# A change to a kernel

A Trainium2 kernel in raw Bass. Each change is traced through the code before it is run; then its result is given, and at the end why.

## The inputs

From the reference program:

~~~python
D_MODEL = 1024
BATCH = 1
SEQ = 1024
DEPTH = 1
CHUNK = 64
Q_BLOCK = 128
MIX_WIDTH = D_MODEL
MLA_HEADS = 4
QK_NOPE_DIM = 128
QK_ROPE_DIM = 64
V_HEAD_DIM = 128
Q_LORA_RANK = 256
KV_LORA_RANK = 128
MLA_WIDTH = MLA_HEADS * V_HEAD_DIM
POOL_WIDTH = MIX_WIDTH - MLA_WIDTH
POOL_WINDOWS = (2, 4, 8, 16)
POOL_GROUPS = len(POOL_WINDOWS)
POOL_GROUP_DIM = POOL_WIDTH // POOL_GROUPS
IN_COLS = Q_LORA_RANK + KV_LORA_RANK + QK_ROPE_DIM + POOL_WIDTH
D_FF = ((8 * D_MODEL + 3 * 256 - 1) // (3 * 256)) * 256
ROPE_THETA = 10000.0
EPS = 1e-6
SM_SCALE = (QK_NOPE_DIM + QK_ROPE_DIM) ** -0.5
N_MOD = 6
kernel_name = "hybrid_mla_pool_adaln_block"
_drawn_inputs = setup_inputs
def setup_inputs(seed: int = 0) -> dict:
    key = jax.random.key(seed)
    ks = jax.random.split(key, 24)
    f32 = jnp.float32
    nrm = lambda k, shape, s: jax.random.normal(k, shape, f32) * s
    gain = lambda k, shape: 1.0 + 0.05 * jax.random.normal(k, shape, f32)
    x = jax.random.normal(ks[0], (BATCH, SEQ, D_MODEL), f32)
    c = jax.random.normal(ks[1], (BATCH, D_MODEL), f32)
    offset = jax.random.randint(ks[2], (BATCH, 1), 0, 8192, dtype=jnp.int32)
    positions = offset + jnp.arange(SEQ, dtype=jnp.int32)[None, :]
    return {
        "x": x,
        "c": c,
        "positions": positions,
        "w_ada": nrm(ks[3], (DEPTH, D_MODEL, N_MOD * D_MODEL), 0.5 * D_MODEL ** -0.5),
        "b_ada": nrm(ks[4], (DEPTH, N_MOD * D_MODEL), 0.02),
        "g_mix": gain(ks[5], (DEPTH, D_MODEL)),
        "w_in": nrm(ks[6], (DEPTH, D_MODEL, IN_COLS), D_MODEL ** -0.5),
        "g_q": gain(ks[7], (DEPTH, Q_LORA_RANK)),
        "g_kv": gain(ks[8], (DEPTH, KV_LORA_RANK)),
        "w_uq": nrm(ks[9], (DEPTH, Q_LORA_RANK, MLA_HEADS, QK_NOPE_DIM + QK_ROPE_DIM), Q_LORA_RANK ** -0.5),
        "w_uk": nrm(ks[10], (DEPTH, KV_LORA_RANK, MLA_HEADS, QK_NOPE_DIM), KV_LORA_RANK ** -0.5),
        "w_uv": nrm(ks[11], (DEPTH, KV_LORA_RANK, MLA_HEADS, V_HEAD_DIM), KV_LORA_RANK ** -0.5),
        "w_pool": nrm(ks[12], (DEPTH, POOL_GROUPS, POOL_GROUP_DIM, POOL_GROUP_DIM), POOL_GROUP_DIM ** -0.5),
        "pool_scale": gain(ks[13], (DEPTH, POOL_WIDTH)),
        "w_o": nrm(ks[14], (DEPTH, MIX_WIDTH, D_MODEL), MIX_WIDTH ** -0.5),
        "g_ffn": gain(ks[15], (DEPTH, D_MODEL)),
        "w_gate": nrm(ks[16], (DEPTH, D_MODEL, D_FF), D_MODEL ** -0.5),
        "w_up": nrm(ks[17], (DEPTH, D_MODEL, D_FF), D_MODEL ** -0.5),
        "w_down": nrm(ks[18], (DEPTH, D_FF, D_MODEL), D_FF ** -0.5),
        "g_final": gain(ks[19], (D_MODEL,)),
    }
def setup_inputs(seed=0):
    import zlib
    import numpy as np
    out = dict(_drawn_inputs(seed))
    spreads = {}
    factors = {'g_mix': 5.294,
     'g_q': 8.0,
     'g_kv': 8.0,
     'w_uk': 2.846,
     'pool_scale': 5.703,
     'g_ffn': 3.862}
    for name, (base, spread) in spreads.items():
        noise = np.random.default_rng([zlib.crc32(name.encode()), seed]).standard_normal(out[name].shape)
        drawn = base * np.exp(spread * noise) if base else spread * noise
        out[name] = __import__('jax').numpy.asarray(drawn.astype(out[name].dtype))
    for name, factor in factors.items():
        out[name] = (out[name] * factor).astype(out[name].dtype)
    return out
~~~

## The kernel

This version passes the check below. Parts that the changes do not touch are left out, as marked.

~~~python
from contextlib import ExitStack
import numpy as np
import concourse.bass as bass
from concourse import mybir
ALU = mybir.AluOpType
ACT = mybir.ActivationFunctionType
AX = mybir.AxisListType
F32 = mybir.dt.float32
F32R = mybir.dt.float32r
BF16 = mybir.dt.bfloat16
I32 = mybir.dt.int32
P = 128
SEQ = 1024
D = 1024
KT = D // P
NT = SEQ // P
HALF = 512
HEADS = 4
NOPE = 128
ROPE = 64
RH = ROPE // 2
QR = 256
LAT = 128
VD = 128
TM = QR + LAT + ROPE
TMW = TM + ROPE
# ... lines 27 to 31 left out
NC = FT // 2
HK = KT // 2
EPS = 1e-6
SCALE = float((NOPE + ROPE) ** -0.5)
MASKED = -float(2.0 ** 100)
HI, LO = 0, 1
# ... lines 38 to 40 left out
N_ROWS = 48 + 8 + 8 + 4
ROW_MIX, ROW_FFN, ROW_POOL = 48, 56, 64
# ... lines 43 to 51 left out
def hybrid_block(nc, x, c, positions, w_ada, b_ada, g_mix, w_in, g_q, g_kv, w_uq, w_uk, w_uv,
# ... lines 53 to 57 left out
    def at(name, kb, shape, dt=F32):
        return nc.alloc_sbuf_tensor_at(name, shape, dt, offset=base + int(kb * KB))
    def sem(name):
        return enter(nc.semaphore(name))
    X = at("X", 0, [P, NT, D])
# ... lines 63 to 69 left out
    WP = at("WP", 24.5, [P, 2, GROUPS, P], F32R)
# ... lines 71 to 77 stand in the diff
    QS = at("QS", 64, [P, HEADS, SEQ], F32R)
    WTM = at("WTM", 96, [P, 2, KT, TM], F32R)
    WTMraw = at("WTMraw", 110, [P, KT, TM])
# ... lines 81 to 83 left out
    WUVraw = at("WUVraw", 122, [P, HEADS, VD])
    WU = at("WU", 124, [P, 2, 2, KT, P], F32R)
    WUraw = at("WUraw", 124, [P, 2, 2, KT, P])
    ADAS = at("ADAS", 124, [P, 4, 4, HALF])
# ... lines 88 to 94 left out
    TMO = at("TMO", 156, [P, NT, TMW])
    JUNK = at("JUNK", 188, [P, SEQ])
    ACC = at("ACC", 172, [P, 2, HALF])
# ... lines 98 to 102 left out
    GQ = at("GQ", 194, [P, QR])
    GKV = at("GKV", 195, [P, LAT])
    ROWS = at("ROWS", 195.5, [P, P])
    ANG = at("ANG", 176, [P, NT, RH])
# ... lines 107 to 113 stand in the diff
    WO0raw = at("WO0raw", 140, [P, KT, HALF])
# ... lines 115 to 122 left out
    JUNK2 = at("JUNK2", 180, [P, SEQ])
# ... lines 124 to 153 left out
    IDENT = at("IDENT", 196, [P, P])
    ONES = at("ONES", 196.5, [P, P])
# ... lines 156 to 158 left out
    def small(name, n, dt=F32):
        nonlocal o
        t = at(name, o, [P, n], dt)
        o += (4 * n + 31) // 32 * 32 / KB
        return t
# ... lines 164 to 169 stand in the diff
    POSI = small("POSI", NT, I32)
    POSF = small("POSF", NT)
    FREQ = small("FREQ", RH)
    INV = small("INV", 16)
    SS = small("SS", 16)
    VAR = small("VAR", 16)
    RS = small("RS", 16)
# ... lines 177 to 179 left out
    NEGM = small("NEGM", 32)
    SUM = small("SUM", 32)
# ... lines 182 to 185 left out
    SS4 = small("SS4", 4)
    RS3 = small("RS3", NT)
    assert o <= 199.8
    GT1 = at("GT1", 199.8125, [P, D])
    GT2 = at("GT2", 203.8125, [P, D])
# ... lines 191 to 197 stand in the diff
        qr_done qr_raw qr_rot qr_dup qr_T qr_hi qr_lo qn_done qn_hi qn_lo ql_done ql_hi ql_lo
# ... lines 199 to 201 left out
        tw_in tw_sum tw_out a11_out a22_out s_out a12_out""".split()
# ... lines 203 to 209 stand in the diff
    wu_in = [sem(f"wu_in{i}") for i in range(2)]
    wo_in = [sem(f"wo_in{i}") for i in range(4)]
    B = {}
    def counted_on(name, of, so_far):
        S[name], B[name] = S[of], so_far
    counted_on("d_hi", "lt_hi", NT)
    counted_on("d_ready", "lt_lo", NT)
# ... lines 217 to 229 stand in the diff
    counted_on("w12next_hi", "wuv_hi", 1)
    counted_on("w12next_ready", "wp_ready", 1)
    counted_on("xd_in", "wtm1", 16)
# ... lines 233 to 239 stand in the diff
    win_d = w_in.rearrange("l (k p) n -> p (l k) n", p=P)
# ... lines 241 to 244 left out
    hs_d = nc.dram_tensor("h_scratch", (7, NC, P, HALF), F32, kind="Internal").ap()
# ... lines 246 to 258 stand in the diff
        return ap.rearrange("p a b -> p (a b)")
    def tok(t):
        return slice(t * P, (t + 1) * P)
    def half(i):
        return slice(i * HALF, (i + 1) * HALF)
# ... lines 264 to 270 left out
    GORDER = list(range(GROUPS - 1, -1, -1))
# ... lines 272 to 314 left out
    @block.sync
# ... lines 316 to 348 stand in the diff
        sp.dma_start(GKV[:], g_kv.rearrange("l n -> (l n)").partition_broadcast(P)).then_inc(S["gkv_in"], 16)
        sp.wait_ge(S["gt_zero"], 1)
        sp.dma_start(GT1[0:1, :], b_ada[:, 2 * D:3 * D]).then_inc(S["gt_in"], 16)
# ... lines 352 to 368 stand in the diff
        load_wu(3)
        sp.wait_ge(S["acc_done"], 8)
        sp.dma_start(WUQraw[:], wuq_d).then_inc(S["wuq_in"], 16)
        sp.dma_start(WUKraw[:], w_uk.rearrange("l c h d -> c (l h) d")).then_inc(S["wuk_in"], 16)
        sp.wait_ge(S["ql_done"], 8)
        for i in range(4):
            sp.dma_start(WO0raw[:, 2 * i:2 * i + 2, :], wo_d[:, 2 * i:2 * i + 2, half(0)]).then_inc(wo_in[i], 16)
        for q in range(N_MOD):
            if q >= 4:
                sp.wait_ge(S["mod_step"], B["mod_step"] + q - 3)
            ch, t = 6 + q // KT, q % KT
            sp.dma_start(MODRING[q % 4][:], ada_d[:, t, ch * HALF:(ch + 1) * HALF]).then_inc(mod_in[q % 4], 16)
        for n_, tiles in ((4, (7, 6, 3, 2)), (NT, (5, 4))):
# ... lines 382 to 385 left out
        for k in WO1_ORDER:
            sp.dma_start(WOraw[1][k], wo_d[:, k, half(1)]).then_inc(wo_in[k % 4], 16)
# ... lines 388 to 442 left out
        for n in range(NC):
            last = n == NC - 1
# ... lines 445 to 522 left out
    def _(pool):
        steps = 0
        def then(ins):
            nonlocal steps
            steps += 1
            ins.then_inc(S["pool_step"], 1)
            pool.wait_ge(S["pool_step"], steps)
        then(pool.memset(IDENT[:], 0.0))
        then(pool.affine_select(out=IDENT[:], in_=IDENT[:], compare_op=ALU.not_equal, fill=1.0, base=0,
                                pattern=[[-1, P]], channel_multiplier=1))
# ... lines 533 to 538 left out
        pool.memset(ONES[:], 1.0).then_inc(S["pool_const"], 1)
        pool.memset(GT1[:], 0.0).then_inc(S["gt_zero"], 1)
        for i in range(4):
# ... lines 542 to 556 stand in the diff
        for table, trig in ((0, COS), (1, SIN)):
# ... lines 558 to 560 left out
        both = TMO[:, :, QR + LAT:TMW].rearrange("p t (c a d) -> p t c a d", c=2, a=2)
        def twice(ap):
            return ap.rearrange("p t (o d) -> p t o d", o=1).broadcast_to([P, NT, 2, RH])
# ... lines 564 to 570 stand in the diff
        pool.tensor_scalar(flat(WP[:, HI]), flat(WPraw[:]), 1.0, 0.0, ALU.mult, ALU.add).then_inc(S["wp_hi"], 1)
        pool.wait_ge(S["wuv_in"], 16)
        pool.tensor_scalar(flat(WUV[:, HI]), flat(WUVraw[:]), 1.0, 0.0, ALU.mult, ALU.add).then_inc(S["wuv_hi"], 1)
# ... lines 574 to 602 left out
        for q in range(N_MOD):
            ch, t = divmod(q, KT)
# ... lines 605 to 668 left out
        for pair in range(1, NC):
# ... lines 670 to 676 left out
        def gated_in(j, part, c_, t):
            then(pool.tensor_tensor(part[:, j, :], part[:, j, :], GT2[:, half(c_)], ALU.mult))
            pool.tensor_tensor(XD[t][:, half(c_)], XD[t][:, half(c_)], part[:, j, :], ALU.add).then_inc(S["xd_part"], 1)
        pool.wait_ge(S["gt_ready"], 4)
# ... lines 681 to 691 left out
        for j in range(4):
            pool.wait_ge(S["ss3"], B["ss3"] + 4 + j + 1)
            pool.tensor_tensor(XD[4 + j][:, half(1)], XD[4 + j][:, half(1)], GT1[:, half(1)], ALU.mult).then_inc(S["xd_gain"], 1)
    @block.scalar
# ... lines 696 to 736 stand in the diff
                act.wait_ge(S["u_done"], 2 * i + hf + 1)
                act.activation(U[:, g, PADW + hf * HALF:PADW + (hf + 1) * HALF], PS[:, hf, :], ACT.Copy).then_inc(S["u_out"], 1)
        def lt_hi(t):
            act.wait_ge(S["lt_T"], t + 1)
            b = 2 + t % 4
            act.activation(LT[:, :, HI, tok(t)], PS[:, b, 0:3 * P].rearrange("p (k n) -> p k n", k=3), ACT.Copy)
            act.activation(KRT[:, HI, tok(t)], PS[:, b, 3 * P:], ACT.Copy).then_inc(S["lt_hi"], 1)
        def pooled_hi(i):
            g = GORDER[i]
            act.wait_ge(S["pooled"], i + 1)
# ... lines 747 to 752 stand in the diff
# ... lines 753 to 756 left out
        act.activation(WUQ[:, HI].rearrange("p k h d -> p (k h d)"), WUQraw[:].rearrange("p k h d -> p (k h d)"),
                       ACT.Copy).then_inc(S["wuq_hi"], 1)
        u_out(3)
        act.wait_ge(S["wukT"], 1)
        act.activation(WUK[:, HI].rearrange("p h c -> p (h c)"), PS[:, 6, :], ACT.Copy).then_inc(S["wuk_hi"], 1)
        for i, t in enumerate(BLOCKS):
            act.wait_ge(S["qr_done"], i + 1)
            act.activation(QRAW[:, t].rearrange("p h d -> p (h d)"), PS[:, 2 + i % 2, 0:HEADS * ROPE], ACT.Copy).then_inc(S["qr_raw"], 1)
            if i % 2 == 1:
                pooled_hi(i // 2)
        def pm_y(m):
            g, hf = GORDER[m // 2], m % 2
            act.wait_ge(S["pm_done"], m + 1)
            act.activation(HTf[:, 4 + g, half(hf)], PS[:, m % 2, :], ACT.Copy,
                           scale=COLS[:, ROW_POOL + g:ROW_POOL + g + 1]).then_inc(S["pm_y"], 1)
        def ql_hi(i):
            hf, h = 1 - i // 4, i % 4
# ... lines 774 to 794 left out
        def softmax_exp(n_, b, h):
# ... lines 796 to 800 left out
            act.activation(PR[:, h, 0:(b + 1) * P], flat(PS[:, sl:sl + 2, :])[:, 0:(b + 1) * P], ACT.Exp,
                           scale=SCALE, bias=NEGM[:, m:m + 1], accum_out=SUM[:, m:m + 1]).then_inc(S["exp_done"], 1)
# ... lines 803 to 824 left out
        def pm_hi(i):
            g, hf = GORDER[i // 2], i % 2
# ... lines 827 to 861 left out
        def modulate2(t):
            act.wait_ge(S["t2"], t + 1)
            act.wait_ge(S["modcols"], 2)
            for k in range(KT):
                bank = 4 + 2 * (t % 2) + k // 4
                out_ = HBf[:, k // HK, 2, k % HK, tok(t)] if t < 4 else HTf[:, k, tok(t)]
                last = act.activation(out_, PS[:, bank, (k % 4) * P:(k % 4 + 1) * P], ACT.Identity,
                                      scale=G2[:, k:k + 1], bias=MOD[:, 16 + k:17 + k])
# ... lines 870 to 966 left out
        for n in range(1, NC):
            last = n == NC - 1
# ... lines 969 to 1021 left out
        for j in range(4):
            act.wait_ge(S["xd_part"], B["xd_part"] + 8 + j + 1)
            act.wait_ge(S["ss3"], B["ss3"] + 4 + j)
            squares3(XD[4 + j][:, half(1)], HALF, SS4[:, j:j + 1])
        for j in range(4):
            act.wait_ge(S["xd_rest"], B["xd_rest"] + 4 + j + 1)
            act.wait_ge(S["ss3"], B["ss3"] + 8 + j)
# ... lines 1029 to 1031 left out
            act.activation(XD[4 + j][:, half(1)], XD[4 + j][:, half(1)], ACT.Copy, scale=RS3[:, 4 + j:5 + j]).then_inc(S["fin_act"], 1)
    @block.vector
    def _(dve):
        steps = 0
        def then(ins):
            nonlocal steps
            steps += 1
            ins.then_inc(S["dve_step"], 1)
            dve.wait_ge(S["dve_step"], steps)
        def inverse_root(res, ss, cols, width, done):
# ... lines 1042 to 1048 stand in the diff
            then(dve.tensor_scalar(r.bitcast(I32), ri, -1.0, RSQRT_MAGIC, ALU.mult, ALU.add))
            for step in range(3):
                if cols == 1:
                    then(dve.tensor_scalar(rt, r, r, VHALF[:], ALU.mult, ALU.mult))
                else:
                    then(dve.tensor_tensor(rt, r, r, ALU.mult))
                    then(dve.scalar_tensor_tensor(rt, rt, -0.5, v, ALU.mult, ALU.mult))
                ins = dve.scalar_tensor_tensor(r, rt, 1.5, r, ALU.add, ALU.mult)
                if step < 2:
                    then(ins)
            ins.then_inc(done, 1)
        def accumulate(j):
            buf, s, v = ada_piece(j)
            o_, kh = divmod(j, 2)
            ch = DVE_CHUNKS[o_]
            dve.wait_ge(s, v)
            gate_sum = ch in (4, 5, 10, 11)
            if gate_sum:
                dve.wait_ge(S["gt_in"], 16 if ch < 6 else 32)
                acc = (GT1 if ch < 6 else GT2)[:, half(ch % 2)]
            else:
                acc = ACC[:, ch % 2]
                if kh == 0 and o_ >= 2:
                    dve.wait_ge(S["colsum"], o_ - 1)
            for t in range(4):
                cs = CS[:, 4 * kh + t:4 * kh + t + 1]
                if not gate_sum and kh == 0 and t == 0:
                    ins = dve.tensor_scalar(acc, buf[:, t, :], cs, None, ALU.mult)
                else:
                    ins = dve.scalar_tensor_tensor(acc, buf[:, t, :], cs, acc, ALU.mult, ALU.add)
                if t < 3:
                    then(ins)
            ins.then_inc(S["acc_done"], 1)
            dve.wait_ge(S["acc_done"], j + 1)
        def xn1(t):
# ... lines 1084 to 1091 stand in the diff
        for t in range(NT):
            ins = dve.tensor_scalar(ANG[:, t, :], FREQ[:], POSF[:, t:t + 1], None, ALU.mult)
        then(ins)
        for turns in (4096.0, 1.0):
            then(dve.tensor_scalar(TURN[:], ANG[:], float(1 / (2 * np.pi * turns)), ROUND_MAGIC, ALU.mult, ALU.add))
            then(dve.tensor_scalar(TURN[:], TURN[:], -ROUND_MAGIC, None, ALU.add))
            for part in two_pi_parts():
# ... lines 1099 to 1134 stand in the diff
        def gate(n_):
            dve.wait_ge(S["colsum"], (3, 4, 9, 10)[n_])
# ... lines 1137 to 1142 stand in the diff
        dve.wait_ge(S["sin_ready"], 1)
        then(dve.tensor_tensor(COS[:], SHALF[:], SHALF[:], ALU.mult))
        then(dve.tensor_scalar(COS[:], COS[:], -2.0, 1.0, ALU.mult, ALU.add))
        then(dve.tensor_tensor(SIN[:], SQUART[:], SQUART[:], ALU.mult))
# ... lines 1147 to 1165 stand in the diff
            dve.wait_ge(S["lt_hi"], t + 1)
            b = 2 + t % 4
            dve.tensor_tensor(LT[:, :, LO, tok(t)], PS[:, b, 0:3 * P].rearrange("p (k n) -> p k n", k=3),
                              LT[:, :, HI, tok(t)].bitcast(F32), ALU.subtract)
            lo(KRT[:, LO, tok(t)], PS[:, b, 3 * P:], KRT[:, HI, tok(t)], S["lt_lo"])
        def pooled(i):
# ... lines 1172 to 1174 left out
            dve.scalar_tensor_tensor(U[:, g, PADW:], sums, 1.0 / 2 ** (g + 1), U[:, g, PADW:],
                                     ALU.mult, ALU.subtract).then_inc(S["pooled"], 1)
        lt_lo(0)
# ... lines 1178 to 1184 stand in the diff
        dve.wait_ge(S["wuv_hi"], 1)
        lo(flat(WUV[:, LO]), flat(WUVraw[:]), flat(WUV[:, HI]), S["wuv_ready"])
        accumulate(7)
        pooled(0)
        for t in range(4, NT):
# ... lines 1190 to 1197 stand in the diff
        pooled(2)
        def pool_lo(i):
            g = GORDER[i]
            dve.wait_ge(S["pool_hi"], i + 1)
            lo(UR[:, g, PADW:], U[:, g, PADW:], POOLHI[:, g], S["pool_lo"])
# ... lines 1203 to 1205 left out
        dve.wait_ge(S["wuk_hi"], 1)
# ... lines 1207 to 1212 stand in the diff
            lo(HT[:, LO, 4 + g, half(hf)], HTf[:, 4 + g, half(hf)], HT[:, HI, 4 + g, half(hf)], S["pm_lo"])
        def ql_lo(i):
            hf, h = 1 - i // 4, i % 4
# ... lines 1216 to 1466 left out
        for pair in range(1, NC):
            last = pair == NC - 1
# ... lines 1469 to 1520 left out
            dve.tensor_tensor(XD[t][:, half(c_)], XD[t][:, half(c_)], DTMP[:, j % 2, :], ALU.add).then_inc(S["xd_rest"], 1)
# ... lines 1522 to 1529 left out
        for j in range(4):
            rest(4, j, 4 + j, 0)
            dve.wait_ge(S["ss3"], B["ss3"] + 8 + j + 1)
# ... lines 1533 to 1538 left out
    def _(pe):
# ... lines 1540 to 1545 left out
        def col_sum(o_):
            ch = DVE_CHUNKS[o_]
# ... lines 1548 to 1601 stand in the diff
                        ).then_inc(S["u_done"], 1)
        def turn_latents(t):
# ... lines 1604 to 1606 left out
                pe.wait_ge(S["lt_lo"], t - 3)
# ... lines 1608 to 1625 stand in the diff
        pe.wait_ge(S["wuq_ready"], 1)
        pe.wait_ge(S["lt_lo"], NT)
        for i, t in enumerate(BLOCKS):
            if i >= 2:
                pe.wait_ge(S["qr_raw"], i - 1)
            product(PS[:, 2 + i % 2, 0:HEADS * ROPE].rearrange("p (h d) -> p h d", h=HEADS),
                    [(LT[:, k, a, tok(t)], WUQ[:, b, k, :, NOPE:]) for k in range(2) for a, b in PASSES]).then_inc(S["qr_done"], 1)
# ... lines 1633 to 1635 left out
        for m in range(2 * GROUPS):
            g, hf = GORDER[m // 2], m % 2
# ... lines 1638 to 1642 left out
        def q_nope(i):
            hf, h = 1 - i // 4, i % 4
            if i == 0:
                pe.wait_ge(S["wuk_ready"], 1)
            if i >= 2:
                pe.wait_ge(S["qn_lo"], i - 1)
            product(PS[:, 4 + i % 2, :], [(WUQ[:, a, k, h, 0:NOPE], LT[:, k, b, half(hf)]) for k in range(2) for a, b in PASSES]
                    ).then_inc(S["qn_done"], 1)
# ... lines 1651 to 1656 stand in the diff
        def turn_rope(i):
# ... lines 1658 to 1660 left out
                pe.wait_ge(S["qr_lo"], i - 1)
# ... lines 1662 to 1667 stand in the diff
# ... lines 1668 to 1771 left out
        def stage(n, p, m):
# ... lines 1773 to 1802 left out
            for z, (l, r) in enumerate(terms):
                ins = pe.matmul(PS[:, bank, :], l, r, start=fresh and z == 0, stop=z == len(terms) - 1,
                                skip_group_check=not fresh)
# ... lines 1806 to 1859 left out
~~~

## The check

Each version is built for the chip and then run in the instruction-level simulator with its race detector on. The run must end, and the outputs must be finite and agree with the reference within bounds. A version can fail by a data race, a semaphore race, a deadlock, NaN or inf, wrong values, a read of memory that it has not written, or a refusal by the build. The simulator fills memory that was never written with NaN and refuses most reads of bytes that still belong to an earlier tile.

## Change 1, to the kernel above

~~~diff
--- before.py
+++ after.py
@@ -71,7 +71,6 @@
     WPraw = at("WPraw", 26.5, [P, GROUPS, P])
     HT = at("HT", 32, [P, 2, KT, SEQ], F32R)
     HTf = at("HTf", 64, [P, KT, SEQ])
-    ADA0 = at("ADA0", 32, [P, 4, 4, HALF])
     QRAW = at("QRAW", 32, [P, NT, HEADS, ROPE])
     QN = at("QN", 40, [P, 2, 2, HALF], F32R)
     POOLHI = at("POOLHI", 64, [P, GROUPS, SEQ], F32R)
@@ -107,7 +106,8 @@
     TURN = at("TURN", 177, [P, NT, RH])
     SHALF = at("SHALF", 178, [P, NT, RH])
     SQUART = at("SQUART", 179, [P, NT, RH])
-    SHROW = at("SHROW", 180, [P, 2, HALF])
+    SCROW = at("SCROW", 180, [P, 2, HALF])
+    BROW = at("BROW", 182, [P, HALF])
     QH0 = at("QH0", 124, [P, HEADS, 2, HALF], F32R)
     QL0 = at("QL0", 156, [P, HEADS, 2, HALF], F32R)
     WO0lo = at("WO0lo", 140, [P, KT, HALF], F32R)
@@ -164,6 +164,7 @@
     COLS = small("COLS", N_ROWS)
     MOD = small("MOD", 32)
     G1 = small("G1", KT)
+    SHP = small("SHP", 2 * KT, F32R)
     G2 = small("G2", KT)
     CT = small("CT", KT)
     CS = small("CS", KT)
@@ -191,7 +192,7 @@
     PS = enter(nc.psum_tensor("PS", [P, 8, HALF], F32))
     names = """c_in rows_in pos_in freq_in gq_in gkv_in gt_in wp_in wuv_in wuq_in wuk_in gfin_in out_done
         pool_const act_silu ang_ready sin_ready trig_ready dve_step pool_step
-        ss1 rs1 xn1 t1 gt_zero acc_done sh1_rows sh1_out sh1_sum colsum modcols gt_ready rowsT
+        ss1 rs1 xn1 t1 gt_zero acc_done sc1_rows sc1_out sc1_sum colsum modcols gt_ready rowsT
         hmod h_hi h_ready wtm_hi wtm_ready tm_done tm_out tm_norm kr_ready ckv_hi ckv_ready
         wu_hi wu_ready u_done u_out windowed pooled lt_T lt_hi lt_lo pool_hi pool_lo wp_hi wp_ready pm_done pm_y pm_hi pm_lo
         wuq_hi wuq_ready wukT wuk_hi wuk_ready wuv_hi wuv_ready
@@ -203,7 +204,7 @@
     S = {n: sem(n) for n in names}
     x_in = [sem(f"x_in{t}") for t in range(NT)]
     sc1_in = [sem(f"sc1_in{i}") for i in range(4)]
-    sh1_in = [sem(f"sh1_in{i}") for i in range(4)]
+    ring_more = [sem(f"ring_more{i}") for i in range(4)]
     ada_in = [sem(f"ada_in{i}") for i in range(2)]
     wtm_in = [sem(f"wtm_in{i}") for i in range(4)]
     S["wtm0"], S["wtm1"], S["wtm2"] = wtm_in[0], wtm_in[1], wtm_in[2]
@@ -217,13 +218,20 @@
     counted_on("d_tile", "tm_done", NT)
     counted_on("d_copied", "tm_out", NT)
     counted_on("d_add", "tm_norm", NT)
-    counted_on("xd_part", "h_ready", NT)
-    counted_on("xd_rest", "h_hi", NT)
-    counted_on("ss3", "hmod", NT)
+    counted_on("xd_part", "h_ready", 2 * KT)
+    counted_on("xd_rest", "h_hi", 2 * KT)
+    counted_on("ss3", "hmod", 1)
+    counted_on("bias_row", "sc1_rows", 2)
+    counted_on("bias_out", "sc1_out", 2)
+    counted_on("bias_all", "sc1_sum", 2)
+    counted_on("sh1_ready", "rowsT", 1)
+    counted_on("tm_sq", "ss1", NT)
+    counted_on("tm_bias", "ang_ready", 1)
+    S["cols"] = S["hmod"]
     counted_on("rs3", "kr_ready", 1)
     counted_on("xd_gain", "lt_T", NT)
     counted_on("fin", "xn1", NT)
-    counted_on("fin_act", "t1", NT)
+    counted_on("fin_act", "t1", 2 * KT)
     counted_on("w12first_in", "wtm0", 16)
     counted_on("w12first_hi", "wp_hi", 1)
     counted_on("w12next_in", "wtm2", 16)
@@ -233,7 +241,7 @@
     counted_on("mod_step", "windowed", GROUPS)
     mod_in = [wtm_in[3], S["wuv_in"], S["wuq_in"], S["wuk_in"]]
     N_MOD = 4 * KT
-    ring_in = [(x_in[e], 32) if e < NT else ((sc1_in + sh1_in)[e - NT], 16) for e in range(16)]
+    ring_in = [(x_in[e], 32) if e < NT else (ring_more[e - NT], 0) if e < NT + 4 else (sc1_in[e - NT - 4], 16) for e in range(16)]
     x_d = x.rearrange("b (t p) d -> (b t) p d", p=P)
     out_d = out.rearrange("b (t p) d -> (b t) p d", p=P)
     ada_d = w_ada.rearrange("l (p t) n -> p (l t) n", t=KT)
@@ -246,13 +254,11 @@
     ts_d = nc.dram_tensor("t_scratch", (4, NC, P, HALF), F32, kind="Internal").ap()
     wo_d = w_o.rearrange("l (k p) n -> p (l k) n", p=P)
     wuq_d = w_uq.rearrange("l (k p) h d -> p (l k) h d", p=P)
-    DVE_CHUNKS = (2, 3, 4, 5, 10, 11)
+    DVE_CHUNKS = (0, 1, 4, 5, 10, 11)
     N_PIECES = 2 * len(DVE_CHUNKS)
     def ada_piece(j):
-        if j < 4:
-            return ADA0[:, j], sc1_in[j], 16
         ring = ADA1 if j < 8 else ADA3
-        return ring[:, j % 2], ada_in[j % 2], 16 * ((j - 4) // 2 + 1)
+        return ring[:, j % 2], ada_in[j % 2], 16 * (j // 2 + 1)
     def ada_source(ch, kh):
         return ada_d[:, 4 * kh:4 * kh + 4, ch * HALF:(ch + 1) * HALF]
     def flat(ap):
@@ -316,33 +322,34 @@
     def _(sp):
         def load_ada(j):
             buf, s, _ = ada_piece(j)
-            if j == 4:
-                sp.wait_ge(S["sh1_rows"], 1)
-            if j >= 4:
+            if j == 0:
+                sp.wait_ge(S["sc1_rows"], 2)
+            if j >= 2:
                 sp.wait_ge(S["acc_done"], j - 1)
             sp.dma_start(buf, ada_source(DVE_CHUNKS[j // 2], j % 2)).then_inc(s, 16)
         sp.dma_start(CT[:], c.rearrange("b (p t) -> p (b t)", t=KT)).then_inc(S["c_in"], 16)
-        def load_sh1(j):
-            sp.dma_start(ADAS[:, j], ada_source(j // 2, j % 2)).then_inc(sh1_in[j], 16)
+        def load_sc1(j):
+            sp.dma_start(ADAS[:, j], ada_source(2 + j // 2, j % 2)).then_inc(sc1_in[j], 16)
+        def load_wtm(i):
+            sp.dma_start(WTMraw[:, 2 * i:2 * i + 2, :], win_d[:, 2 * i:2 * i + 2, 0:TM]).then_inc(wtm_in[i], 16)
         def load_x(t):
             sp.dma_start(X[:, t, :], x_d[t]).then_inc(x_in[t], 16)
-        load_sh1(0)
-        load_ada(0)
+        load_x(0)
+        load_x(1)
         for src, r, n in ((b_ada, 0, 48), (g_mix, ROW_MIX, 8), (g_ffn, ROW_FFN, 8), (pool_scale, ROW_POOL, 4)):
             sp.dma_start(ROWS[r:r + n, :], src.rearrange("l (r n) -> (l r) n", n=P)).then_inc(S["rows_in"], 16)
         sp.dma_start(POSI[:], positions.rearrange("b (t p) -> p (b t)", p=P), allow_slow_non_contiguous=True).then_inc(S["pos_in"], 16)
         sp.dma_start(FREQ[:], freqs.partition_broadcast(P)).then_inc(S["freq_in"], 16)
-        load_sh1(1)
-        load_ada(1)
-        load_sh1(2)
-        load_ada(2)
-        load_sh1(3)
-        load_x(0)
-        load_ada(3)
-        for t in range(1, 4):
-            load_x(t)
-        for i in range(4):
-            sp.dma_start(WTMraw[:, 2 * i:2 * i + 2, :], win_d[:, 2 * i:2 * i + 2, 0:TM]).then_inc(wtm_in[i], 16)
+        load_x(2)
+        load_x(3)
+        load_sc1(0)
+        load_sc1(1)
+        load_wtm(0)
+        load_wtm(1)
+        load_sc1(2)
+        load_sc1(3)
+        load_wtm(2)
+        load_wtm(3)
         for t in range(4, NT):
             load_x(t)
         sp.dma_start(GQ[:], g_q.rearrange("l n -> (l n)").partition_broadcast(P)).then_inc(S["gq_in"], 16)
@@ -352,17 +359,19 @@
         def load_wu(i):
             g = GORDER[i]
             sp.dma_start(WUraw[:, i % 2, LO], win_d[:, :, TM + g * P:TM + (g + 1) * P]).then_inc(wu_in[i % 2], 16)
-        sp.wait_ge(S["sh1_rows"], 1)
+        sp.wait_ge(S["sc1_rows"], 1)
         load_wu(0)
         load_wu(1)
+        for j in range(4):
+            load_ada(j)
+        sp.wait_ge(S["t1"], 2 * KT)
+        sp.dma_start(WPraw[:], w_pool.rearrange("l g c d -> c (l g) d")).then_inc(S["wp_in"], 16)
         load_ada(4)
         load_ada(5)
-        sp.wait_ge(S["t1"], NT)
-        sp.dma_start(WPraw[:], w_pool.rearrange("l g c d -> c (l g) d")).then_inc(S["wp_in"], 16)
+        sp.wait_ge(S["bias_row"], B["bias_row"] + 1)
+        sp.dma_start(WUVraw[:], w_uv.rearrange("l c h v -> c (l h) v")).then_inc(S["wuv_in"], 16)
         load_ada(6)
         load_ada(7)
-        sp.wait_ge(S["tm_done"], NT)
-        sp.dma_start(WUVraw[:], w_uv.rearrange("l c h v -> c (l h) v")).then_inc(S["wuv_in"], 16)
         sp.wait_ge(S["u_done"], 2)
         load_wu(2)
         sp.wait_ge(S["u_done"], 4)
@@ -542,15 +551,13 @@
             pool.wait_ge(wtm_in[i], 16)
             pool.tensor_scalar(flat(WTM[:, HI, 2 * i:2 * i + 2, :]), flat(WTMraw[:, 2 * i:2 * i + 2, :]),
                                1.0, 0.0, ALU.mult, ALU.add).then_inc(S["wtm_hi"], 1)
-        for t in range(NT):
-            pool.wait_ge(S["hmod"], t + 1)
-            pool.tensor_scalar(HT[:, HI, :, tok(t)], HTf[:, :, tok(t)], 1.0, 0.0, ALU.mult, ALU.add).then_inc(S["h_hi"], 1)
         def wu_hi(g):
             pool.wait_ge(wu_in[g % 2], 16 * (g // 2 + 1))
             pool.tensor_scalar(flat(WU[:, g % 2, HI]), flat(WUraw[:, g % 2, LO]), 1.0, 0.0, ALU.mult, ALU.add).then_inc(S["wu_hi"], 1)
         wu_hi(0)
         wu_hi(1)
-        pool.wait_ge(S["tm_out"], NT)
+        wu_hi(2)
+        pool.wait_ge(S["tm_bias"], B["tm_bias"] + 4)
         pool.wait_ge(S["trig_ready"], 1)
         pool.memset(U[:, :, 0:PADW], 0.0)
         keys = TMO[:, :, QR + LAT:TM].rearrange("p t (a d) -> p t a d", a=2)
@@ -564,7 +571,6 @@
         pool.tensor_tensor(both[:, :, :, 0], twice(ropeK[:, 0, :, 0]), twice(ropeK[:, 1, :, 1]), ALU.subtract)
         then(pool.tensor_tensor(both[:, :, :, 1], twice(ropeK[:, 1, :, 0]), twice(ropeK[:, 0, :, 1]), ALU.add))
         pool.memset(WIN[:, :, 0:PADW], 0.0).then_inc(S["kr_ready"], 1)
-        wu_hi(2)
         pool.wait_ge(S["tm_norm"], NT)
         pool.tensor_scalar(CKV[:, HI], TMO[:, :, QR:QR + LAT], 1.0, 0.0, ALU.mult, ALU.add).then_inc(S["ckv_hi"], 1)
         pool.wait_ge(S["wp_in"], 16)
@@ -696,41 +702,52 @@
     def _(act):
         act.wait_ge(S["c_in"], 16)
         act.activation(CS[:], CT[:], ACT.Silu).then_inc(S["act_silu"], 1)
-        act.wait_ge(S["ang_ready"], 1)
-        act.activation(SHALF[:], ANG[:], ACT.Sin, scale=0.5)
-        act.activation(SQUART[:], ANG[:], ACT.Sin, scale=0.25).then_inc(S["sin_ready"], 1)
         def squares1(t):
             act.wait_ge(x_in[t], 16)
             act.activation(JUNK[:], X[:, t, :], ACT.Square, accum_out=SS[:, t:t + 1]).then_inc(S["ss1"], 1)
             act.wait_ge(S["ss1"], t + 1)
-        def modulate1(t):
-            act.wait_ge(S["t1"], t + 1)
-            act.wait_ge(S["modcols"], 1)
-            for k in range(KT):
-                last = act.activation(HTf[:, k, tok(t)], PS[:, 2 * (t % 2) + k // 4, (k % 4) * P:(k % 4 + 1) * P],
-                                      ACT.Identity, scale=G1[:, k:k + 1], bias=MOD[:, k:k + 1])
-            last.then_inc(S["hmod"], 1)
+        def rows_out(i):
+            act.wait_ge(S["sc1_rows"], i + 1)
+            act.activation(SCROW[0:1, i], PS[0:1, 4 + 2 * i, :], ACT.Copy).then_inc(S["sc1_out"], 1)
+        def scaled_hi(q):
+            hf, k = divmod(q, KT)
+            act.wait_ge(S["t1"], q + 1)
+            act.wait_ge(S["modcols"], 1 if k < 4 else 2)
+            act.activation(HT[:, HI, k, half(hf)], PS[:, k % 4, :], ACT.Copy, scale=G1[:, k:k + 1]).then_inc(S["h_hi"], 1)
         def tm_out(t):
             act.wait_ge(S["tm_done"], t + 1)
-            b = 4 + t % 2
-            act.activation(TMO[:, t, 0:TM], PS[:, b, 0:TM], ACT.Copy)
-            act.activation(JUNK2[:, 0:QR], PS[:, b, 0:QR], ACT.Square, accum_out=SS[:, t:t + 1])
-            act.activation(JUNK2[:, QR:QR + LAT], PS[:, b, QR:QR + LAT], ACT.Square,
-                           accum_out=SS[:, 8 + t:9 + t]).then_inc(S["tm_out"], 1)
-            act.wait_ge(S["tm_out"], t + 1)
-        squares1(0)
-        act.wait_ge(S["sh1_rows"], 1)
-        act.activation(SHROW[0:1], PS[0:1, 4:6, :], ACT.Copy).then_inc(S["sh1_out"], 1)
-        for t in range(1, 4):
+            act.activation(TMO[:, t, 0:TM], PS[:, 4 + t % 4, 0:TM], ACT.Copy).then_inc(S["tm_out"], 1)
+        def tm_squares(t):
+            act.wait_ge(S["tm_bias"], B["tm_bias"] + t // 2 + 1)
+            act.activation(JUNK2[:, 0:QR], TMO[:, t, 0:QR], ACT.Square, accum_out=SS[:, t:t + 1])
+            act.activation(JUNK2[:, QR:QR + LAT], TMO[:, t, QR:QR + LAT], ACT.Square,
+                           accum_out=SS[:, 8 + t:9 + t]).then_inc(S["tm_sq"], 1)
+            act.wait_ge(S["tm_sq"], B["tm_sq"] + t + 1)
+        for t in range(4):
             squares1(t)
-        for t in range(NT):
-            modulate1(t)
-            if t < 4:
-                squares1(t + 4)
-            if t >= 3:
-                tm_out(t - 3)
-        for t in range(NT - 3, NT):
+        rows_out(0)
+        for q in range(4):
+            scaled_hi(q)
+        rows_out(1)
+        for q in range(4, KT):
+            scaled_hi(q)
+        for t in range(4, NT):
+            squares1(t)
+        tm_out(0)
+        tm_out(1)
+        for q in range(KT, KT + 4):
+            scaled_hi(q)
+        tm_out(2)
+        tm_out(3)
+        for q in range(KT + 4, 2 * KT):
+            scaled_hi(q)
+        act.wait_ge(S["ang_ready"], 1)
+        act.activation(SHALF[:], ANG[:], ACT.Sin, scale=0.5)
+        act.activation(SQUART[:], ANG[:], ACT.Sin, scale=0.25).then_inc(S["sin_ready"], 1)
+        for t in range(4, NT):
             tm_out(t)
+        act.wait_ge(S["bias_row"], B["bias_row"] + 1)
+        act.activation(BROW[0:2, 0:TM], PS[0:2, 3, 0:TM], ACT.Copy).then_inc(S["bias_out"], 1)
         def u_out(i):
             g = GORDER[i]
             for hf in range(2):
@@ -747,6 +764,8 @@
             act.wait_ge(S["u_done"], 2 * GROUPS)
             act.activation(POOLHI[:, g], U[:, g, PADW:], ACT.Copy).then_inc(S["pool_hi"], 1)
         u_out(0)
+        for t in range(NT):
+            tm_squares(t)
         u_out(1)
         for t in range(4):
             lt_hi(t)
@@ -1042,7 +1061,8 @@
             v, r, rt, ri = VAR[:, 0:cols], RS[:, 0:cols], RT[:, 0:cols], RI[:, 0:cols]
             if res is not None:
                 r = res
-            then(dve.tensor_scalar(v, ss, 1.0 / width, EPS, ALU.mult, ALU.add))
+            if ss is not None:
+                then(dve.tensor_scalar(v, ss, 1.0 / width, EPS, ALU.mult, ALU.add))
             if cols == 1:
                 dve.tensor_scalar(VHALF[:], v, -0.5, None, ALU.mult)
             then(dve.tensor_scalar(ri, v.bitcast(I32), 1, None, ALU.logical_shift_right))
@@ -1084,8 +1104,6 @@
             dve.tensor_scalar(X[:, t, :], X[:, t, :], RS[:, t:t + 1], None, ALU.mult).then_inc(S["xn1"], 1)
         def lo(out_, full, hi, ready):
             dve.tensor_tensor(out_, full, hi.bitcast(F32), ALU.subtract).then_inc(ready, 1)
-        dve.wait_ge(S["act_silu"], 1)
-        accumulate(0)
         dve.wait_ge(S["pos_in"], 16)
         dve.wait_ge(S["freq_in"], 16)
         then(dve.tensor_copy(POSF[:], POSI[:]))
@@ -1099,36 +1117,51 @@
                 ins = dve.scalar_tensor_tensor(ANG[:], TURN[:], -part * turns, ANG[:], ALU.mult, ALU.add)
                 then(ins)
         dve.sem_inc(S["ang_ready"], 1)
-        for j in range(1, 4):
-            accumulate(j)
-        dve.wait_ge(S["rowsT"], 1)
-        dve.tensor_copy(COLS[:], PS[:, 6, 0:N_ROWS])
+        dve.wait_ge(S["act_silu"], 1)
         def roots1(t0):
             dve.wait_ge(S["ss1"], t0 + 2)
             inverse_root(RS[:, t0:t0 + 2], SS[:, t0:t0 + 2], 2, D, S["rs1"])
             dve.wait_ge(S["rs1"], t0 // 2 + 1)
             xn1(t0)
             xn1(t0 + 1)
-        def h_lo(t):
-            dve.wait_ge(S["h_hi"], t + 1)
-            lo(HT[:, LO, :, tok(t)], HTf[:, :, tok(t)], HT[:, HI, :, tok(t)], S["h_ready"])
-        roots1(0)
-        dve.wait_ge(S["colsum"], 2)
-        dve.wait_ge(S["sh1_sum"], 1)
-        then(dve.tensor_tensor(MOD[:, 0:16], PS[:, 7, 0:16], COLS[:, 0:16], ALU.add))
-        dve.scalar_tensor_tensor(G1[:], MOD[:, 8:16], 1.0, COLS[:, ROW_MIX:ROW_MIX + 8], ALU.add, ALU.mult).then_inc(S["modcols"], 1)
-        for i in range(4):
-            if i == 1:
-                roots1(2)
-            if i == 2:
-                h_lo(0)
+        def scaled_lo(q):
+            hf, k = divmod(q, KT)
+            dve.wait_ge(S["h_hi"], q + 1)
+            dve.scalar_tensor_tensor(HT[:, LO, k, half(hf)], PS[:, k % 4, :], G1[:, k:k + 1],
+                                     HT[:, HI, k, half(hf)].bitcast(F32), ALU.mult, ALU.subtract).then_inc(S["h_ready"], 1)
+        def scale_columns(i):
+            c = slice(8 + 4 * i, 12 + 4 * i)
+            dve.wait_ge(S["sc1_sum"], i + 1)
+            then(dve.tensor_tensor(MOD[:, c], PS[:, 7, c], COLS[:, c], ALU.add))
+            dve.scalar_tensor_tensor(G1[:, 4 * i:4 * i + 4], MOD[:, c], 1.0, COLS[:, ROW_MIX + 4 * i:ROW_MIX + 4 * i + 4],
+                                     ALU.add, ALU.mult).then_inc(S["modcols"], 1)
+        def wtm_lo(i):
             dve.wait_ge(S["wtm_hi"], i + 1)
             lo(flat(WTM[:, LO, 2 * i:2 * i + 2, :]), flat(WTMraw[:, 2 * i:2 * i + 2, :]),
                flat(WTM[:, HI, 2 * i:2 * i + 2, :]), S["wtm_ready"])
-        for t in range(1, NT):
-            h_lo(t)
-            if t in (1, 3):
-                roots1(t + 3)
+        roots1(0)
+        roots1(2)
+        dve.wait_ge(S["rowsT"], 1)
+        dve.tensor_copy(COLS[:], PS[:, 6, 0:N_ROWS]).then_inc(S["cols"], 1)
+        dve.wait_ge(S["cols"], 1)
+        scale_columns(0)
+        scaled_lo(0)
+        wtm_lo(0)
+        scaled_lo(1)
+        scaled_lo(2)
+        wtm_lo(1)
+        scaled_lo(3)
+        scale_columns(1)
+        scaled_lo(4)
+        wtm_lo(2)
+        scaled_lo(5)
+        wtm_lo(3)
+        scaled_lo(6)
+        scaled_lo(7)
+        roots1(4)
+        roots1(6)
+        for q in range(KT, 2 * KT):
+            scaled_lo(q)
         def wu_lo(g):
             dve.wait_ge(S["wu_hi"], g + 1)
             lo(flat(WU[:, g % 2, LO]), flat(WUraw[:, g % 2, LO]), flat(WU[:, g % 2, HI]), S["wu_ready"])
@@ -1137,6 +1170,13 @@
             gt = GT1 if n_ < 2 else GT2
             dve.tensor_copy(gt[:, half(n_ % 2)], PS[:, 6 + n_ % 2 if n_ < 2 else n_ % 2, :]).then_inc(S["gt_ready"], 1)
         wu_lo(0)
+        for j in range(4):
+            accumulate(j)
+        dve.wait_ge(S["colsum"], 2)
+        then(dve.tensor_tensor(MOD[:, 0:8], PS[:, 2, 0:8], COLS[:, 0:8], ALU.add))
+        pair = SHP[:].rearrange("p (k a) -> p k a", a=2)
+        then(dve.tensor_copy(pair[:, :, HI], MOD[:, 0:8]))
+        lo(pair[:, :, LO], MOD[:, 0:8], pair[:, :, HI], S["sh1_ready"])
         wu_lo(1)
         accumulate(4)
         accumulate(5)
@@ -1147,19 +1187,24 @@
         then(dve.tensor_scalar(SIN[:], SIN[:], -4.0, 2.0, ALU.mult, ALU.add))
         dve.tensor_tensor(SIN[:], SIN[:], SHALF[:], ALU.mult).then_inc(S["trig_ready"], 1)
         dve.wait_ge(S["tm_out"], NT)
-        inverse_root(None, SS[:, 0:8], 8, QR, S["rs1"])
+        dve.wait_ge(S["bias_all"], B["bias_all"] + 1)
+        shift = PS[:, 2, 0:TM].rearrange("p (o n) -> p o n", o=1).broadcast_to([P, 2, TM])
+        for i in range(4):
+            dve.tensor_tensor(TMO[:, 2 * i:2 * i + 2, 0:TM], TMO[:, 2 * i:2 * i + 2, 0:TM], shift, ALU.add).then_inc(S["tm_bias"], 1)
+        accumulate(6)
+        wu_lo(2)
+        dve.wait_ge(S["tm_sq"], B["tm_sq"] + NT)
+        dve.tensor_scalar(VAR[:, 0:8], SS[:, 0:8], 1.0 / QR, EPS, ALU.mult, ALU.add)
+        then(dve.tensor_scalar(VAR[:, 8:16], SS[:, 8:16], 1.0 / LAT, EPS, ALU.mult, ALU.add))
+        inverse_root(None, None, 16, None, S["rs1"])
         dve.wait_ge(S["rs1"], 5)
         dve.wait_ge(S["gq_in"], 16)
         dve.wait_ge(S["gkv_in"], 16)
         for t in range(NT):
             ins = dve.scalar_tensor_tensor(TMO[:, t, 0:QR], TMO[:, t, 0:QR], RS[:, t:t + 1], GQ[:], ALU.mult, ALU.mult)
-        then(ins)
-        inverse_root(None, SS[:, 8:16], 8, LAT, S["rs1"])
-        dve.wait_ge(S["rs1"], 6)
         for t in range(NT):
-            dve.scalar_tensor_tensor(TMO[:, t, QR:QR + LAT], TMO[:, t, QR:QR + LAT], RS[:, t:t + 1], GKV[:],
+            dve.scalar_tensor_tensor(TMO[:, t, QR:QR + LAT], TMO[:, t, QR:QR + LAT], RS[:, 8 + t:9 + t], GKV[:],
                                      ALU.mult, ALU.mult).then_inc(S["tm_norm"], 1)
-        wu_lo(2)
         dve.wait_ge(S["ckv_hi"], 1)
         lo(CKV[:, LO], TMO[:, :, QR:QR + LAT], CKV[:, HI], S["ckv_ready"])
         def lt_lo(t):
@@ -1178,7 +1223,6 @@
         lt_lo(1)
         lt_lo(2)
         lt_lo(3)
-        accumulate(6)
         wu_lo(3)
         dve.wait_ge(S["wp_hi"], 1)
         lo(flat(WP[:, LO]), flat(WPraw[:]), flat(WP[:, HI]), S["wp_ready"])
@@ -1190,8 +1234,6 @@
             lt_lo(t)
             if t == 5:
                 pooled(1)
-        gate(0)
-        gate(1)
         dve.wait_ge(S["wuq_hi"], 1)
         lo(WUQ[:, LO].rearrange("p k h d -> p (k h d)"), WUQraw[:].rearrange("p k h d -> p (k h d)"),
            WUQ[:, HI].rearrange("p k h d -> p (k h d)"), S["wuq_ready"])
@@ -1207,6 +1249,8 @@
         lo(WUK[:, LO].rearrange("p h c -> p (h c)"), PS[:, 6, :], WUK[:, HI].rearrange("p h c -> p (h c)"), S["wuk_ready"])
         pool_lo(2)
         pool_lo(3)
+        gate(0)
+        gate(1)
         def pm_lo(m):
             g, hf = GORDER[m // 2], m % 2
             dve.wait_ge(S["pm_hi"], m + 1)
@@ -1548,54 +1592,93 @@
             pe.wait_ge(S["acc_done"], 2 * o_ + 2)
             if ch in (4, 5, 10, 11):
                 gt, bank = (GT1, 6 + ch % 2) if ch < 6 else (GT2, ch % 2)
-                if ch == 4:
-                    pe.wait_ge(S["modcols"], 1)
                 pe.matmul(PS[:, bank, :], ONES[:], gt[:, half(ch % 2)], start=True, stop=True).then_inc(S["colsum"], 1)
                 return
             col = 4 * ch
             for j in range(4):
-                ins = pe.matmul(PS[:, 7, col + j:col + j + 1], ACC[:, ch % 2, j * P:(j + 1) * P], ONES[:, 0:1], start=True, stop=True)
+                ins = pe.matmul(PS[:, 2, col + j:col + j + 1], ACC[:, ch % 2, j * P:(j + 1) * P], ONES[:, 0:1], start=True, stop=True)
             ins.then_inc(S["colsum"], 1)
         pe.wait_ge(S["rows_in"], 64)
         pe.transpose(PS[:, 6, 0:N_ROWS], ROWS[0:N_ROWS, :], IDENT[0:N_ROWS, 0:N_ROWS]).then_inc(S["rowsT"], 1)
         pe.wait_ge(S["act_silu"], 1)
-        for ch in range(2):
-            for t in range(KT):
-                if t % 4 == 0:
-                    pe.wait_ge(sh1_in[2 * ch + t // 4], 16)
-                ins = pe.matmul(PS[0:1, 4 + ch, :], CS[:, t:t + 1], ADAS[:, 2 * ch + t // 4, t % 4, :], start=(t == 0), stop=(t == KT - 1))
-        ins.then_inc(S["sh1_rows"], 1)
-        col_sum(0)
-        pe.wait_ge(S["sh1_out"], 1)
-        for k in range(KT):
-            ins = pe.matmul(PS[:, 7, k:k + 1], SHROW[0:1, k // 4, (k % 4) * P:(k % 4 + 1) * P], ONES[0:1, 0:1], start=True, stop=True)
-        ins.then_inc(S["sh1_sum"], 1)
-        col_sum(1)
-        def turn_x1(t):
-            pe.wait_ge(S["xn1"], t + 1)
-            if t >= 2:
-                pe.wait_ge(S["hmod"], t - 1)
-            for k in range(KT):
-                ins = pe.transpose(PS[:, 2 * (t % 2) + k // 4, (k % 4) * P:(k % 4 + 1) * P], X[:, t, k * P:(k + 1) * P], IDENT[:])
-            ins.then_inc(S["t1"], 1)
-        turn_x1(0)
-        turn_x1(1)
-        for t in range(NT):
-            if t < NT - 2:
-                turn_x1(t + 2)
-            pe.wait_ge(S["h_ready"], t + 1)
-            if t >= 2:
-                pe.wait_ge(S["tm_out"], t - 1)
-            for k in range(KT):
-                if t == 0 and k % 2 == 0:
+        def scale_rows(i, kh):
+            if (i, kh) == (1, 0):
+                pe.wait_ge(S["cols"], 1)
+            pe.wait_ge(sc1_in[2 * i + kh], 16)
+            for t in range(4):
+                ins = pe.matmul(PS[0:1, 4 + 2 * i, :], CS[:, 4 * kh + t:4 * kh + t + 1], ADAS[:, 2 * i + kh, t, :],
+                                start=(kh == 0 and t == 0), stop=(kh == 1 and t == 3))
+            if kh == 1:
+                ins.then_inc(S["sc1_rows"], 1)
+        def scale_turn(i):
+            pe.wait_ge(S["sc1_out"], i + 1)
+            for k in range(4):
+                ins = pe.matmul(PS[:, 7, 8 + 4 * i + k:9 + 4 * i + k], SCROW[0:1, i, k * P:(k + 1) * P], ONES[0:1, 0:1],
+                                start=True, stop=True)
+            ins.then_inc(S["sc1_sum"], 1)
+        def turn_x1(hf, k0, tiles):
+            for t in tiles:
+                pe.wait_ge(S["xn1"], t + 1)
+                for k in range(k0, k0 + 4):
+                    q = KT * hf + k
+                    if q >= 4 and t == 4 * hf:
+                        pe.wait_ge(S["h_ready"], q - 3)
+                    ins = pe.transpose(PS[:, k % 4, (t % 4) * P:(t % 4 + 1) * P], X[:, t, k * P:(k + 1) * P], IDENT[:])
+                    if t == 4 * hf + 3:
+                        ins.then_inc(S["t1"], 1)
+        def project(t, k0, k1):
+            if k0 == 0 and t >= 4:
+                pe.wait_ge(S["tm_out"], t - 3)
+            if k0 == 0 and t == 2:
+                pe.wait_ge(S["sc1_out"], 2)
+            if k0 == 0 and t == 3:
+                pe.wait_ge(S["modcols"], 2)
+            for k in range(k0, k1):
+                pe.wait_ge(S["h_ready"], KT * (t // 4) + k + 1)
+                if k % 2 == 0:
                     pe.wait_ge(S["wtm_ready"], k // 2 + 1)
                 for p, (a, b) in enumerate(PASSES):
-                    ins = pe.matmul(PS[:, 4 + t % 2, 0:TM], HT[:, a, k, tok(t)], WTM[:, b, k, :],
-                                    start=(k == 0 and p == 0), stop=(k == KT - 1 and p == 2))
-            ins.then_inc(S["tm_done"], 1)
-        def pool_group(i):
+                    ins = pe.matmul(PS[:, 4 + t % 4, 0:TM], HT[:, a, k, tok(t)], WTM[:, b, k, :],
+                                    start=(k == 0 and p == 0), stop=(k == KT - 1 and p == 2), skip_group_check=True)
+            if k1 == KT:
+                ins.then_inc(S["tm_done"], 1)
+        turn_x1(0, 0, (0, 1))
+        scale_rows(0, 0)
+        turn_x1(0, 0, (2, 3))
+        scale_rows(0, 1)
+        scale_turn(0)
+        scale_rows(1, 0)
+        project(0, 0, 4)
+        scale_rows(1, 1)
+        project(1, 0, 4)
+        scale_turn(1)
+        project(2, 0, 4)
+        turn_x1(0, 4, range(4))
+        project(3, 0, 4)
+        project(0, 4, KT)
+        project(1, 4, KT)
+        turn_x1(1, 0, range(4, NT))
+        project(2, 4, KT)
+        project(3, 4, KT)
+        turn_x1(1, 4, range(4, NT))
+        for t in range(4, NT):
+            project(t, 0, KT)
+            if t == 6:
+                col_sum(0)
+        col_sum(1)
+        def shift_row():
+            pe.wait_ge(S["sh1_ready"], B["sh1_ready"] + 1)
+            for a in (HI, LO):
+                for k in range(KT):
+                    ins = pe.matmul(PS[0:2, 3, 0:TM], SHP[:, 2 * k:2 * k + 2], WTM[:, a, k, :],
+                                    start=(a == HI and k == 0), stop=(a == LO and k == KT - 1))
+            ins.then_inc(S["bias_row"], 1)
+        def shift_all():
+            pe.wait_ge(S["bias_out"], B["bias_out"] + 1)
+            pe.matmul(PS[:, 2, 0:TM], ONES[0:2, :], BROW[0:2, 0:TM], start=True, stop=True).then_inc(S["bias_all"], 1)
+        def pool_group(i, halves=(0, 1)):
             pe.wait_ge(S["wu_ready"], i + 1)
-            for hf in range(2):
+            for hf in halves:
                 if i >= 1:
                     pe.wait_ge(S["u_out"], 2 * i - 1 + hf)
                 product(PS[:, hf, :], [(WU[:, i % 2, a, k, :], HT[:, b, k, half(hf)]) for k in range(KT) for a, b in PASSES]
@@ -1608,18 +1691,19 @@
             for i, c0 in enumerate((0, P, QR, QR + LAT)):
                 ins = pe.transpose(PS[:, 2 + t % 4, i * P:(i + 1) * P], TMO[:, t, c0:c0 + P], IDENT[:])
             ins.then_inc(S["lt_T"], 1)
-        pool_group(0)
+        pool_group(0, (0,))
+        shift_row()
+        pool_group(0, (1,))
+        shift_all()
         pool_group(1)
+        pool_group(2, (0,))
         for t in range(4):
             turn_latents(t)
-        pool_group(2)
+        pool_group(2, (1,))
         for t in range(4, NT):
             turn_latents(t)
-        col_sum(2)
-        col_sum(3)
         pool_group(3)
         pe.wait_ge(S["wuk_in"], 16)
-        pe.wait_ge(S["gt_ready"], 2)
         for h in range(HEADS):
             ins = pe.transpose(PS[:, 6, h * P:(h + 1) * P], WUKraw[:, h, :], IDENT[:])
         ins.then_inc(S["wukT"], 1)
@@ -1651,6 +1735,8 @@
         def q_latent(i):
             h = i % 4
             pe.wait_ge(S["qn_lo"], i + 1)
+            if i < 2:
+                pe.wait_ge(S["gt_ready"], 2 - i)
             if i >= 2:
                 pe.wait_ge(S["ql_lo"], i - 1)
             product(PS[:, 6 + i % 2, :], [(WUK[:, a, h, :], QN[:, i % 2, b, :]) for a, b in PASSES]).then_inc(S["ql_done"], 1)
@@ -1662,6 +1748,9 @@
             for h in range(HEADS):
                 ins = pe.transpose(PS[:, 2 + i % 2, h * P:(h + 1) * P], QRD[:, i % 3, h].rearrange("p a d -> p (a d)"), IDENT[:])
             ins.then_inc(S["qr_T"], 1)
+        pe.wait_ge(S["wuk_ready"], 1)
+        col_sum(2)
+        col_sum(3)
         for i in range(NT):
             q_nope(i)
             if i >= 1:
~~~

### Trace

1. Inventory in diff order.
 - Buffers: ADA0 dropped. SHROW becomes SCROW (180) and BROW (182). SHP is added.
 - Semaphores: sc1_* replace sh1_*, ring_more replaces sh1_in, and counted aliases are rebased. `S["cols"]` is hmod.
 - ADA ring: chunk order 0,1,4,5,10,11; all pieces use the two-slot ring.
 - SP: new load order; the WUVraw load waits on bias_row.
 - Pool: h_hi copies removed, wu_hi(2) earlier, tm_bias replaces the tm_out wait.
 - ACT: scaled_hi, rows_out, tm_squares and the BROW copy are new.
 - DVE: scaled_lo, scale_columns and SHP are new, the bias is added into TMO, one 16-column root replaces two, and gates move later.
 - PE: scale rows, split projections, shift_row, shift_all, later gate sums.

2. SBUF overlap. SCROW takes 4 KiB, 180 to 184; BROW takes 182 to 184, on SCROW[1]. Is SCROW[1] still needed? `rows_out(1)` writes it and `scale_turn(1)` reads it before project(2). BROW is written after bias_row, later on the same PE queue. JUNK2 also starts at 180, but tm_squares writes 384 floats, up to 181.5, clear of BROW. BROW rows 0 and 1 are written before the K=2 matmul reads them. These accesses are ordered.

3. WU over ADAS. ADAS[:,0:2] is 124 to 140 and WU is 124 to 140. `load_wu(0)` waits sc1_rows 1, counted after both pieces of the first row product. The ADA ring's first load waits sc1_rows 2, after all four. Pieces j=0, 1, 7 expect 16, 16, 64 on ada_in[j%2]; a load with j>=2 waits acc_done j-1, so each slot's last reader has finished. WUVraw (122 to 124) overlies the end of WTM; its load waits bias_row, the last WTM reader. WPraw lies inside X (0 to 32), and `t1` reaches 16 only after the last transpose. Each overlay has its wait.

4. Transpose banks. Batch q uses bank k%4. For q=4, `h_ready` must be 1, freeing bank 0; q=8 needs 5; q=15 needs 12. t1 counts once per q, at t=3 or t=7, so scaled_hi(q) reads a full bank. scaled_lo(q) waits h_hi q+1, so ACT and DVE do not share a bank at once. Its one PSUM input and one SBUF input are legal under the Trainium skill's PSUM page, which allows a VectorE instruction one PSUM tensor input.

5. Banks 4 to 7. The first scale row is in bank 4 and project(0) follows `scale_turn(0)`, which waits sc1_out 1. The second is in bank 6, after cols 1 frees the transposed ROWS; project(2) waits sc1_out 2. project(3) in bank 7 waits modcols 2. scale_turn(1) writes bank 7 after project(0) saw h_ready 4, and the chain modcols, h_hi, h_ready puts scale_columns(0)'s read before it. The split projections keep one group open in each of banks 4 to 7, with one start each; the skill's PSUM page clears bits per bank and quadrant, so no group disturbs another.

6. Does the start deadlock? PE project(0,0,4) needs h_ready 4 and wtm_ready 2. DVE gives them before scale_columns(1). ACT reaches rows_out(1) after scaled_hi(3) and waits there for scale_rows(1,1); PE issues that and project(1,0,4), then scale_turn(1), which waits for rows_out(1). DVE continues, ACT's scaled_hi(4) sees modcols 2. tm_out(0) and (1) need project(0,4,8) and project(1,4,8), which precede turn_x1(1,0). This advances.

7. Middle. col_sum(0) after project(6) needs acc_done 2; DVE reaches accumulate after scaled_lo(15) and wu_lo(0). col_sum(1) gives colsum 2, then SHP and sh1_ready; rowsT is already 1, so the target 2 comes only from DVE. shift_row uses bank 3, last read by scaled_lo(15), covered by h_ready 16. Each SHP pair gives rows HI·W and LO·W, and the ones matmul adds them. shift_all needs ACT's BROW copy, which precedes u_out(0).

8. wu_hi(2) now precedes Pool's key work. It needs load_wu(2), behind u_done 2, bias_row and load_ada(7), which needs acc_done 6. DVE reaches accumulate(5) without Pool's rope. tm_bias comes from DVE without Pool, tm_squares follow u_out(0), and wu_lo(2) follows accumulate(6). No cycle results. Pool's rope may now run beside tm_squares; the address of its ropeK scratch is left out, so an overlap with JUNK2 cannot be tested.

9. Counters: h_hi, h_ready and t1 total 16 and xd_part, xd_rest, fin_act start at 16. hmod totals 1 and ss3 starts at 1. ss1 is 8 before tm_sq, ang_ready 1 before tm_bias. ring_more starts at 0 and sc1_in at 16, matching ring_in. VAR and RS hold 16 columns; the sizes of RT and RI are left out.

10. Late gates. col_sum(2) waits wuk_ready, so bank 6 is read first; DVE copies GT1, and q_latent(0) waits gt_ready 2. pool_lo(2) and (3) precede the gates, so the pooled matmuls can finish.

11. modcols. Who else waits on it? Formerly G1 raised it once, and modulate1 waited 1. Unchanged `modulate2` has `act.wait_ge(S["modcols"], 2)` before reading `scale=G2[:, k:k + 1], bias=MOD[:, 16 + k:17 + k]`. The second count therefore belonged to the writer of G2 and MOD[16:32]. Now scale_columns(0) and scale_columns(1) each raise it, reaching 2 during the first projection. modulate2's wait is met long before G2 exists. No hunk raises it to 3.

12. Could another wait order G2? modulate2 also waits `t2`, a transpose count. If DVE writes G2 before the normalisation feeding the first transpose, that chain carries the order; those DVE lines are left out. On the printed lines the only wait naming the column producer is now void. Engines run unsynchronised, says the architecture page, so ACT may read G2 while DVE writes it.

13. Weighing: the early phase, overlays and counts hold. The stale threshold of modcols is the one fault found; whether t2 hides it rests on unseen DVE order. Were it hidden, the riskiest new access would be WUVraw over WTM, closed by the bias_row wait. The forecast is an unordered read of G2 or MOD in modulate2, reported as a data race, with a fair chance that t2 covers it.

Verdict before the run: it fails with a data race (chance of passing: 45 in 100).

### Result

The version passed the check. It also gave the right result on a Trainium2 chip.

## Why change 1 passed

A near version failed with a data race:

~~~text
RaceCondition: Single-core race (core 0)
READ(COLS_195) without proper synchronization with prior op WRITE(COLS_195) which is DVE instruction #52, but this READ is only synchronized with DVE instructions through #51.
Prior Instruction I-3230 : DVE TensorCopy wait:S[rowsT]>=1 out=[dt.float32@COLS_195_set:[[68, 128], [1, 68]]] in=[dt.float32@PS_set+3072:[[4096, 128], [1, 68]]]  update:S[hmod]++1
Current Instruction I-3232 : DVE TensorTensor wait:S[sc1_sum]>=1 out=[dt.float32@MOD_196_set+8:[[32, 128], [1, 4]]] in=[dt.float32@PS_set+3592:[[4096, 128], [1, 4]], dt.float32@COLS_195_set+8:[[68, 128], [1, 4]]] op=AluOpType.add  update:S[dve_step]++1
~~~

From that version to this one:

~~~diff
--- before.py
+++ after.py
@@ -371,8 +371,8 @@
         sp.wait_ge(S["bias_row"], B["bias_row"] + 1)
         sp.dma_start(WUVraw[:], w_uv.rearrange("l c h v -> c (l h) v")).then_inc(S["wuv_in"], 16)
+        load_ada(6)
+        load_ada(7)
         sp.wait_ge(S["u_done"], 2)
         load_wu(2)
-        load_ada(6)
-        load_ada(7)
         sp.wait_ge(S["u_done"], 4)
         load_wu(3)
@@ -1144,4 +1144,5 @@
         dve.wait_ge(S["rowsT"], 1)
         dve.tensor_copy(COLS[:], PS[:, 6, 0:N_ROWS]).then_inc(S["cols"], 1)
+        dve.wait_ge(S["cols"], 1)
         scale_columns(0)
         scaled_lo(0)
@@ -1178,4 +1179,6 @@
         lo(pair[:, :, LO], MOD[:, 0:8], pair[:, :, HI], S["sh1_ready"])
         wu_lo(1)
+        accumulate(4)
+        accumulate(5)
         dve.wait_ge(S["sin_ready"], 1)
         then(dve.tensor_tensor(COS[:], SHALF[:], SHALF[:], ALU.mult))
@@ -1189,6 +1192,6 @@
         for i in range(4):
             dve.tensor_tensor(TMO[:, 2 * i:2 * i + 2, 0:TM], TMO[:, 2 * i:2 * i + 2, 0:TM], shift, ALU.add).then_inc(S["tm_bias"], 1)
+        accumulate(6)
         wu_lo(2)
-        accumulate(4)
         dve.wait_ge(S["tm_sq"], B["tm_sq"] + NT)
         dve.tensor_scalar(VAR[:, 0:8], SS[:, 0:8], 1.0 / QR, EPS, ALU.mult, ALU.add)
@@ -1222,9 +1225,9 @@
         lt_lo(3)
         wu_lo(3)
-        accumulate(5)
         dve.wait_ge(S["wp_hi"], 1)
         lo(flat(WP[:, LO]), flat(WPraw[:]), flat(WP[:, HI]), S["wp_ready"])
         dve.wait_ge(S["wuv_hi"], 1)
         lo(flat(WUV[:, LO]), flat(WUVraw[:]), flat(WUV[:, HI]), S["wuv_ready"])
+        accumulate(7)
         pooled(0)
         for t in range(4, NT):
@@ -1232,9 +1235,7 @@
             if t == 5:
                 pooled(1)
-        accumulate(6)
         dve.wait_ge(S["wuq_hi"], 1)
         lo(WUQ[:, LO].rearrange("p k h d -> p (k h d)"), WUQraw[:].rearrange("p k h d -> p (k h d)"),
            WUQ[:, HI].rearrange("p k h d -> p (k h d)"), S["wuq_ready"])
-        accumulate(7)
         pooled(2)
         def pool_lo(i):
~~~

The near version broke at the consumption of `COLS`. `dve.tensor_copy(COLS[:], PS[:, 6, 0:N_ROWS]).then_inc(S["cols"], 1)` was there followed at once by `scale_columns(0)`, whose first operation reads `COLS[:, c]` on the same engine.

The near version lacked `dve.wait_ge(S["cols"], 1)`. Its message names I-3230, the copy (DVE #52), and I-3232, the `MOD` add, which waits only on `sc1_sum` and is ordered with DVE only through #51. That wait cannot help: `scale_turn(0)` raises `sc1_sum`, and PE waits for `cols` only later, in `scale_rows(1, 0)`.

The Vector page gives the rule: the DRAIN does not make a same-engine read-after-write safe, and a semaphore does. The message enforces the same rule. The added wait closes the pair, since `S["cols"] = S["hmod"]` can reach 1 only by this copy before then.

In the kernel before the change, `roots1(0)` stood between the copy and the add, and its `then` steps waited for later DVE work. The change moves `roots1(0)` and `roots1(2)` ahead of the copy, so no such step stands between it and the add.

The trace in hindsight. Steps 12 and 13 went wrong. Step 11 counted correctly that two `modcols` increments satisfy `act.wait_ge(S["modcols"], 2)` early, but step 13 treated a wait that no longer orders G2 as a race. `modulate2` first executes `act.wait_ge(S["t2"], t + 1)`, a second route that step 12 noticed and then discounted. The clean run implies some path orders the columns, likely that one; the G2 writer is not printed, so the exact chain is not shown by any run. The race that the trace forecast is thus not reported in the passing version.

No step visited the DVE read after its own write. Step 5 used `cols` only for PE. The printed copy, its new wait and `scale_columns(0)` would have shown both the hazard and its closing line. The counts in steps 3, 4, 8 and 9 recount correctly.

To carry over. When a reordering removes work between a VectorE write and its VectorE reader, check for a completion wait that covers that write. A threshold met too early shows a data race only if the consumer's other waits do not carry the order.
